# A change to a kernel

A Trainium2 kernel in raw Bass. Each change is traced through the code before it is run; then its result is given, and at the end why.

## The inputs

From the reference program:

~~~python
D_MODEL = 1024
BATCH = 1
SEQ = 512
DEPTH = 2
GRID_W = 64
Q_BLOCK = 128
N_BRANCHES = 4
BRANCH_WIDTH = 256
A_Q_HEADS = 4
A_KV_HEADS = 2
A_HEAD_DIM = 64
ROPE_THETA = 10000.0
SSM_HEADS = 4
SSM_HEAD_DIM = 64
SSM_GROUPS = 2
SSM_STATE = 128
SSM_CONV = 5
SSM_CHUNK = 128
DIFF_HEADS = 4
DIFF_QK_DIM = 32
DIFF_V_DIM = 64
REL_BUCKETS = 32
REL_MAX_DIST = 128
SGU_GROUPS = 4
SGU_GROUP_DIM = 64
SGU_CHUNK = 128
N_EXPERTS = 16
EC_CAPACITY = 2
D_FF_EXPERT = 1024
PLE_DIM = 256
EPS = 1e-6
IN_SIZES = (
    A_Q_HEADS * A_HEAD_DIM, A_KV_HEADS * A_HEAD_DIM, A_KV_HEADS * A_HEAD_DIM,
    SSM_HEADS * SSM_HEAD_DIM, SSM_HEADS * SSM_HEAD_DIM,
    SSM_GROUPS * SSM_STATE, SSM_GROUPS * SSM_STATE, SSM_HEADS, SSM_HEADS,
    DIFF_HEADS * 2 * DIFF_QK_DIM, DIFF_HEADS * 2 * DIFF_QK_DIM, DIFF_HEADS * DIFF_V_DIM,
    2 * SGU_GROUPS * SGU_GROUP_DIM,
)
IN_WIDTH = sum(IN_SIZES)
CONV_CH = SSM_HEADS * SSM_HEAD_DIM + 2 * SSM_GROUPS * SSM_STATE
HEAD_DIM = 64
BLOCK = 128
def setup_inputs(seed=0):
    out = dict(first_inputs(seed))
    for name, value in second_inputs(seed + 1).items():
        if name != "x":
            out[name + "_2"] = value
    return out
def setup_inputs(seed=0):
    import zlib
    import numpy as np
    out = dict(_drawn_inputs(seed))
    spreads = {}
    factors = {'g_qnorm': 8.0,
     'g_knorm': 8.0,
     'd_skip': 3.976,
     'g_sgu': 2.807,
     'b_spatial': 2.767,
     'g_ple': 4.825,
     'norm_g_2': 8.0,
     'b_ada_2': 6.608,
     'sinks_2': 64.0,
     'w_br_a_2': 2.898,
     'w_br_b_2': 2.775}
    for name, (base, spread) in spreads.items():
        noise = np.random.default_rng([zlib.crc32(name.encode()), seed]).standard_normal(out[name].shape)
        drawn = base * np.exp(spread * noise) if base else spread * noise
        out[name] = __import__('jax').numpy.asarray(drawn.astype(out[name].dtype))
    for name, factor in factors.items():
        out[name] = (out[name] * factor).astype(out[name].dtype)
    return out
~~~

## The kernel

This version passes the check below. Parts that the changes do not touch are left out, as marked.

~~~python
from contextlib import ExitStack
import itertools
import math
import numpy as np
import concourse.bass as bass
from concourse import mybir
F32 = mybir.dt.float32
F32R = mybir.dt.float32r
ACT = mybir.ActivationFunctionType
ALU = mybir.AluOpType
AX_X = mybir.AxisListType.X
P = 128
S = 512
# ... lines 14 to 29 left out
SIGNALS = [
# ... lines 31 to 38 left out
    "stage_a", "stage_b", "stage_c", "stage_d", "stage_e", "stage_f", "stage_g", "stage_h", "pool_ready",
    "slab_landed_0", "slab_landed_1", "slab_landed_2", "slab_hi", "slab_lo", "dense_ready", "dense_scalar", "dense_vector", "rotated",
    "relu_used", "side_landed_0", "side_landed_1", "gate_done", "merged_sum", "merged_hi", "x_loaded", "sink_done",
    "stick_logits", "stick_log", "stick_ln", "stick_sums", "stick_subtracted", "stick_copied", "stick_probs", "stick_output", "stick_taken",
# ... lines 43 to 46 left out
        self.bank = 0
# ... lines 48 to 54 left out
class Tally:
    def __init__(self):
        self.counts, self.name, self.value = {}, None, 0
    def add(self, name):
        self.name = name
        self.value = self.counts[name] = self.counts.get(name, 0) + 1
        return 1
def mixer_kernel(nc, a, out):
    with ExitStack() as ctx:
# ... lines 64 to 91 left out
        T = sb("work", [P, 6144])
# ... lines 93 to 99 left out
        PS = ctx.enter_context(nc.psum_tensor("ps", [P, 8, 512], F32))
# ... lines 101 to 121 left out
        def load_constants():
# ... lines 123 to 125 left out
            with nc.Block() as block:
# ... lines 127 to 142 left out
                def _(e):
                    for c in range(2):
                        e.wait_ge(s["stage_c"], c + 1)
                        e.activation(rows[:, c, :], PS[0:4, c, :], ACT.Copy).then_inc(s["stage_b"], 1)
                    e.wait_ge(s["landed_0"], 32)
                    e.activation(ident_once[:, :], ident, ACT.Copy).then_inc(s["hi_ready"], 1)
                    e.activation(neg_lt_once[:, :], neg_lt, ACT.Copy).then_inc(s["hi_ready"], 1)
# ... lines 150 to 159 left out
        def turn_to_float32(e, s, n, scale_col=None, bias_col=None):
            for j in range(n):
# ... lines 162 to 165 left out
                if scale_col is None:
                    ins = e.activation(dst, src, ACT.Copy)
                elif bias_col is None:
                    ins = e.activation(dst, src, ACT.Copy, scale=scale_col[:, j:j + 1])
# ... lines 170 to 172 left out
        def scaled_hi(e, s, n, scale_col):
            for j in range(n):
                e.wait_ge(s["turned"], j + 1)
                e.activation(T_hi[:, j, :], PS[:, j % 4, :], ACT.Copy, scale=scale_col[:, j:j + 1]).then_inc(s["turned_taken_scalar"], 1)
# ... lines 177 to 194 left out
        def norm_stage(loads, scale_col, bias_col=None, experts_of=None, save=False, slabs=None, ple=None):
# ... lines 196 to 198 left out
            with nc.Block() as block:
# ... lines 200 to 219 left out
                def _(e):
                    st = Tally()
                    e.activation(root, ident[:, 0:4], ACT.Sqrt).then_inc(s["scalar_step"], st.add("scalar_step"))
                    for t in range(2):
                        e.wait_ge(s[st.name], st.value)
                        e.activation(junk, X[:, t, :], ACT.Square, accum_out=ssq[:, t:t + 1]).then_inc(s["scalar_step"], st.add("scalar_step"))
                    e.wait_ge(s[st.name], st.value)
                    e.activation(junk[:, 0:1], ssq[:, 0:1], ACT.Copy).then_inc(s["squares_ready"], 1)
# ... lines 228 to 230 left out
                    for t in range(2, NT):
                        e.activation(U[:, t, :], X[:, t, :], ACT.Copy, scale=rstd[:, t:t + 1]).then_inc(s["scaled_by_scalar"], 1)
                    if loads:
                        e.wait_ge(s["inputs_loaded"], 16 * len(loads))
                    if ple is not None:
                        e.wait_ge(slot_loaded[0], EXPERT_LOADS + 16)
                        e.activation(W_hi[:, 0, :], landing[:, 0, :], ACT.Copy).then_inc(s["slab_hi"], 1)
# ... lines 238 to 241 left out
                    if slabs is not None:
                        e.wait_ge(s["slab_landed_0"], 16)
                        e.activation(ring_hi[:, 0, :], ring_land[:, 0, :], ACT.Copy).then_inc(s["slab_hi"], 1)
                @block.vector
                def _(e):
                    st = Tally()
                    for t in range(2, NT):
                        if t > 2:
                            e.wait_ge(s[st.name], st.value)
                        e.tensor_tensor_reduce(squares, X[:, t, :], X[:, t, :], 1.0, 0.0, ALU.mult, ALU.add, ssq[:, t:t + 1]).then_inc(s["vector_step"], st.add("vector_step"))
                    e.wait_ge(s[st.name], st.value)
# ... lines 253 to 279 left out
        def split_hi(e, s, kh, width):
            n = 4 * width
            e.activation(W_hi[:, kh, 0:n], landing[:, kh, 0:n], ACT.Copy).then_inc(s["hi_ready"], 1)
# ... lines 283 to 287 left out
        def rope_tile(e, s, st, step, x, heads, parts, table, t, tmp_a, tmp_b):
# ... lines 289 to 297 left out
            e.wait_ge(s[st.name], st.value)
# ... lines 299 to 305 left out
        def front_stage(l):
# ... lines 307 to 365 left out
            with nc.Block() as block:
# ... lines 367 to 546 left out
                def _(e):
                    st = Tally()
                    def to_hi(q):
# ... lines 550 to 553 left out
                        e.activation(ring_hi[:, q % 3, :], ring_land[:, q % 3, :], ACT.Copy).then_inc(s["slab_hi"], 1)
                    def evict(o):
                        e.wait_ge(s["dense_ready"], step_of_tile(o) + 1)
                        src = PS[:, o % 4, :]
                        t = (o - 6) % 4
                        if o < 6:
                            e.activation(x_pad[:, o, 2:514], src, ACT.Copy).then_inc(s["dense_scalar"], 1)
                        elif o < 10:
                            e.activation(Z[:, t, Z_Z:Z_Z + 256], src[:, 0:256], ACT.Copy, scale=0.5)
                            e.activation(Z[:, t, C_V:C_V + 256], src[:, 256:512], ACT.Copy).then_inc(s["dense_scalar"], 1)
                        elif o < 14:
                            e.activation(Z[:, t, A_QK:A_QK + 512], src, ACT.Copy).then_inc(s["dense_scalar"], 1)
                        elif o < 18:
                            e.activation(Z[:, t, D_UV:D_UV + 512], src, ACT.Copy).then_inc(s["dense_scalar"], 1)
                        else:
                            e.activation(Z[:, o - 18, C_Q:C_Q + 512], src, ACT.Copy).then_inc(s["dense_scalar"], 1)
# ... lines 570 to 579 left out
                    def take_tokens(t):
                        e.wait_ge(s["turned"], t + 1)
                        e.activation(tok[:, t, :], PS[:, 4 + t, :], ACT.Copy).then_inc(s["turned_taken_scalar"], 1)
# ... lines 583 to 587 left out
                    e.activation(dt_hi[:, :, :], dt_land.rearrange("p (k n) -> p k n", k=KD), ACT.Copy).then_inc(s["hi_ready"], 1)
# ... lines 589 to 593 left out
                    e.activation(dt_T, PS[0:8, 7, :], ACT.Copy).then_inc(dt_taken, 1)
                    e.wait_ge(s["inputs_loaded"], 80)
                    e.activation(ea, alog, ACT.Exp).then_inc(s["scalar_step"], st.add("scalar_step"))
                    evict(0)
                    e.wait_ge(s["stage_a"], 1)
                    e.activation(sp, dtx, ACT.Abs).then_inc(s["scalar_step"], st.add("scalar_step"))
                    e.wait_ge(s[st.name], st.value)
                    e.activation(sp, sp, ACT.Exp, scale=-1.0).then_inc(s["scalar_step"], st.add("scalar_step"))
                    e.wait_ge(s[st.name], st.value)
                    e.activation(sp, sp, ACT.Ln, bias=1.0).then_inc(s["stage_b"], 1)
                    evict(1)
                    evict(2)
# ... lines 606 to 608 left out
                    evict(3)
                    for i in range(4):
                        decay_exp(i)
                    evict(4)
# ... lines 613 to 615 left out
                    evict(5)
# ... lines 617 to 625 left out
                    evict(6)
                    for t in range(NT):
                        take_tokens(t)
                    evict(7)
                    evict(8)
                    to_hi(6)
                    evict(9)
# ... lines 633 to 635 left out
                    evict(10)
                    evict(11)
                    to_hi(8)
                    evict(12)
                    square(0)
                    evict(13)
# ... lines 642 to 648 left out
                    for o in range(14, 18):
                        evict(o)
                    e.wait_ge(s["merged_sum"], 3)
                    for o in range(18, 21):
                        evict(o)
                    e.wait_ge(s["merged_sum"], 4)
                    evict(21)
# ... lines 656 to 672 left out
                def _(e):
# ... lines 674 to 687 left out
                    def take_rows(i):
                        d, t = pairs[i]
                        rows = PS[:, 4 + (i + 1) % 4, :].rearrange("p (h n) -> p h n", h=4)
                        last = 0 if d else P - 1
                        e.wait_ge(s["stage_g"], i + 1)
                        inner(e.tensor_copy(r_last[:, d, t, :], rows[:, :, last]))
# ... lines 694 to 774 left out
                    e.tensor_tensor(dtx, PS[:, 6, 0:32].rearrange("p (t c) -> p t c", t=NT), dtb.unsqueeze(1).to_broadcast([P, NT, 8]), ALU.add).then_inc(s["stage_a"], 1)
# ... lines 776 to 846 left out
        def embedding_stage(l):
# ... lines 848 to 850 left out
            with nc.Block() as block:
# ... lines 852 to 895 left out
                def _(e):
# ... lines 897 to 900 left out
                    def add(q):
                        for t in range(NT):
                            d = X[:, t, q * 512:(q + 1) * 512]
                            e.wait_ge(s["exp_done"], NT * q + t + 1)
                            if q:
                                e.wait_ge(s["side_ready"], t + 1)
                            e.tensor_tensor(tmp[:, t, :], sg[:, t, :], PS[:, 4 + t, :], ALU.mult).then_inc(s["gate_used"], st.add("gate_used"))
                            e.wait_ge(s[st.name], st.value)
                            e.tensor_tensor(d, d, tmp[:, t, :], ALU.add).then_inc(s["vector_step"], st.add("vector_step"))
# ... lines 910 to 914 left out
                    e.wait_ge(s[st.name], st.value)
# ... lines 916 to 935 left out
        def route_stage(l):
# ... lines 937 to 944 left out
            with nc.Block() as block:
# ... lines 946 to 952 left out
                def _(e):
# ... lines 954 to 961 left out
                    ins.then_inc(s["stage_a"], 1)
# ... lines 963 to 971 left out
                def _(e):
                    e.wait_ge(s["product_ready"], 1)
                    e.activation(scores_T, PS[0:N_EXP, 3, :], ACT.Copy).then_inc(s["product_taken"], 1)
# ... lines 975 to 977 left out
                    e.activation(aff_T, PS[0:N_EXP, 1, :], ACT.Copy).then_inc(s["stage_e"], 1)
# ... lines 979 to 982 left out
                def _(e):
# ... lines 984 to 987 left out
                    e.wait_ge(s["stage_a"], 1)
                    scores = PS[:, 0, 0:NT * N_EXP].rearrange("p (t n) -> p t n", t=NT)
                    e.tensor_reduce(mx, scores, AX_X, ALU.max).then_inc(s["vector_step"], st.add("vector_step"))
                    e.wait_ge(s[st.name], st.value)
# ... lines 992 to 994 left out
                    e.wait_ge(s[st.name], st.value)
                    e.reciprocal(inv, sm).then_inc(s["vector_step"], st.add("vector_step"))
                    e.wait_ge(s[st.name], st.value)
# ... lines 998 to 1000 left out
                    for _r in range(CAP // 8):
                        e.wait_ge(s[st.name], st.value)
                        e.max(top, left).then_inc(s["vector_step"], st.add("vector_step"))
                        e.wait_ge(s[st.name], st.value)
                        e.match_replace(left, top, left, -1.0).then_inc(s["vector_step"], st.add("vector_step"))
                    e.wait_ge(s[st.name], st.value)
                    e.tensor_scalar(mask, left, 0.0, None, ALU.is_lt).then_inc(s["vector_step"], st.add("vector_step"))
                    e.wait_ge(s[st.name], st.value)
                    e.wait_ge(s["pool_ready"], 1)
                    e.tensor_tensor_scan(rank, ones_row, mask, 0.0, ALU.mult, ALU.add).then_inc(s["vector_step"], st.add("vector_step"))
                    e.wait_ge(s[st.name], st.value)
                    e.tensor_tensor(rank, rank, mask, ALU.mult).then_inc(s["vector_step"], st.add("vector_step"))
                    e.wait_ge(s[st.name], st.value)
# ... lines 1014 to 1016 left out
                    e.wait_ge(s[st.name], st.value)
                    choose(e, 0).then_inc(s["vector_step"], st.add("vector_step"))
                    e.wait_ge(s[st.name], st.value)
        def expert_stage(l, gain_col):
# ... lines 1021 to 1026 left out
            with nc.Block() as block:
# ... lines 1028 to 1044 left out
                def _(e):
                    def gather(i):
                        for k in range(KD):
# ... lines 1048 to 1050 left out
                            if k % 4 == 3:
                                ins.then_inc(s["stage_a"], 1)
                    def pair(i2, par, last):
# ... lines 1054 to 1085 left out
                        if not last:
# ... lines 1087 to 1104 left out
                def _(e):
                    with e.Fori(0, n_pairs) as i:
                        e.wait_ge(s["rotated"], i + 1)
                        e.activation(spread[:, :], PS[:, 4, :], ACT.Copy).then_inc(s["output_ready"], 1)
# ... lines 1109 to 1111 left out
                        e.activation(hid_T[:, 0:512], PS[:, 6, :], ACT.Copy).then_inc(s["stage_f"], 1)
                        e.wait_ge(s["weights_free"], i * 12 + 12)
                        e.wait_ge(s["pool_ready"], i + 1)
                        e.activation(result_hi[:, :, :], PS[:, 4:6, :], ACT.Copy, scale=slot_weight).then_inc(s["output_taken"], 1)
                @block.vector
                def _(e):
                    def take_gathered(i):
                        for b in range(2):
                            e.wait_ge(s["stage_a"], i * 2 + (b + 1))
                            e.tensor_tensor(xe[:, 4 * b:4 * b + 4, :], PS[:, 6 + b, :].rearrange("p (k n) -> p k n", k=4),
                                            gain_col[:, 4 * b:4 * b + 4].unsqueeze(2).to_broadcast([P, 4, P]), ALU.mult).then_inc(s["stage_b"], 1)
                    def pair(i, last):
# ... lines 1124 to 1127 left out
                        if not last:
# ... lines 1129 to 1138 left out
                        if not last:
# ... lines 1140 to 1142 left out
                            d = X[:, t, half * 512:(half + 1) * 512]
                            e.wait_ge(s["side_ready"], i * 8 + (q + 1))
                            e.tensor_tensor(d, d, PS[:, q % 4, :], ALU.add).then_inc(s["stage_h"], 1)
                    take_gathered(0)
                    with e.Fori(0, n_pairs - 1) as i:
                        pair(i, False)
                    pair(n_pairs - 1, True)
        modulation_cols, shift_col, scale_col2 = small[:, 136:152], small[:, 136:144], small[:, 144:152]
        sink_row = small[:, 176:184]
        BRT2 = R[:, 0:6144].rearrange("p (k n) -> p k n", k=12)
        def layer2_stage(l):
            s = signals.stage()
            Xf = X[:, :, :].rearrange("p t d -> p (t d)")
            def tiles(ap, n):
                return ap.rearrange("p (c n) -> p c n", c=n)
            cq_T, ck_T, cv = tiles(Zr[:, 0:2048], 4), tiles(Zr[:, 2048:4096], 4), tiles(Zr[:, 4096:6144], NT)
            aq_T, ak_T, av = cq_T, ck_T, cv
            bq_T, bk_T, bv = tiles(Xf[:, 0:2048], 4), Xf[:, 2048:2560], tiles(Xf[:, 2560:3072], NT)
            iq_T, ik_T = tiles(R[:, 6144:7168], 2), R[:, 7168:7680]
            side = R[:, 6144:7168].rearrange("p (b k n) -> p b k n", b=2, k=4)
            keep = {1: Xf[:, 3072:3328], 2: Zr[:, 10240:10624], 3: Zr[:, 10624:11136]}
            ikw, bv_T, rot = Zr[:, 6144:6656], Zr[:, 6656:7168], [Zr[:, 7168:7680], Xf[:, 3584:4096]]
            dup_rot = Zr[:, 10624:11136]
            th = tiles(Zr[:, 7680:8704], 2)
            ln, wt = tiles(T[:, 0:2560], 2), tiles(T[:, 2560:5120], 2)
            relu = tiles(T[:, 5120:6144], 2)
            sg = tiles(T[:, 5120:6144], 2)
            Pr, Sl, PT = tiles(T[:, 0:2048], 4), tiles(T[:, 2048:4096], 4), tiles(T[:, 4096:5120], 2)
            row_out, tmp_out = T[:, 0:1024], T[:, 1024:1536].rearrange("p (b n) -> p b n", b=2)
            nmax, rsum, rinv, extra, mx = (small[:, 64 * i + 192:64 * i + 256] for i in range(5))
            top = small[:, 0:8]
            iw = small[:, 8:24].rearrange("p (t h) -> p t h", t=NT)
            landed = [s["slab_landed_0"], s["slab_landed_1"], s["slab_landed_2"]]
            side_landed = [s["side_landed_0"], s["side_landed_1"]]
            steps, ready, silus = [], {}, []
            counts = {"dense_scalar": 0, "dense_vector": 0, "rotated": 0}
            def counted(name):
                counts[name] += 1
                return name, counts[name]
            def step(kind, taker, gives=None, **kw):
                taken = counted("dense_scalar" if taker == "S" else "dense_vector")
                if kind == "silu":
                    kw["sigmoid"] = counted("dense_scalar")[1]
                    kw["n"] = len(silus)
                    kw["before"] = silus[-2] if len(silus) >= 2 else None
                    silus.append(taken[1])
                steps.append(dict(kind=kind, taken=taken, by=taker, **kw))
                if kind in ("rope", "dup_add"):
                    taken = counted("rotated")
                    steps[-1]["rotated"] = taken[1]
                if gives is not None:
                    ready[gives] = taken
                    given_at[gives] = len(steps) - 1
                return len(steps) - 1
            given_at, slab_cols = {}, []
            def weights(cols):
                slab_cols.append(cols)
                return len(slab_cols) - 1
            def copy_pair(name, first, dst, by, scale=1.0):
                q = weights(name)
                for h in range(2):
                    step("copy", by[h], (name, first + h), slab=q, half=h, dst=dst[:, first + h, :], rows=P, scale=scale)
            def silu(k, q, h):
                step("silu", "V", ("silu", k), slab=q, half=h, dst=BRT2[:, k, :], rows=P)
            def token_quarter(name, half, dst, by):
                q = weights(name)
                for t in range(NT):
# ... lines 1210 to 1276 left out
            stops = [(h * head + at, what, h) for h in range(8) for at, what in ((0, "logits"), (0, "front"), (67, "logs"), (150, "sums"), (167, "subtract"), (200, "back"))]
# ... lines 1278 to 1366 left out
            z_ps = flat[:, 1024:2304]
# ... lines 1368 to 1388 left out
            with nc.Block() as block:
# ... lines 1390 to 1420 left out
                def _(e):
# ... lines 1422 to 1480 left out
                    def logits(h):
# ... lines 1482 to 1486 left out
                        for kb in (0, 1, 3, 2):
                            e.matmul(z_ps[:, cols(kb, kb)], ck_T[r0:r0 + 64, p, kb * P:(kb + 1) * P], cq_T[r0:r0 + 64, p, kb * P:], start=kb != 3, stop=False, skip_group_check=True)
                        for kb in (0, 1, 3, 2):
                            first = cols(kb, kb).start
                            ins = e.matmul(z_ps[:, first:first + P], ident_once[:, :], neg_lt_once[:, :], start=False, stop=True, skip_group_check=True)
                        ins.then_inc(s["stick_logits"], 1)
                    def sums(h):
                        e.wait_ge(s["stick_ln"], h + 1)
                        for kb in (0, 1, 3, 2):
                            for jb in range(kb, NT):
                                ins = e.matmul(z_ps[:, cols(kb, jb)], minus_tri if jb == kb else minus_ones, ln[:, h % 2, cols(jb, jb)], start=jb == kb, stop=jb == NT - 1)
                        ins.then_inc(s["stick_sums"], 1)
                    def weigh(h):
# ... lines 1500 to 1505 left out
                        for kb in range(NT):
                            ins = e.matmul(PS[r0:r0 + 64, 7, kb * P:], cv[:, kb, h * 64:(h + 1) * 64], wt[:, h % 2, cols(kb, kb)], start=kb == 0, stop=kb == NT - 1)
                        ins.then_inc(s["stick_output"], 1)
# ... lines 1509 to 1565 left out
                def _(e):
                    st_ = Tally()
                    evicted, last = set(), -1
                    def to_hi(q):
# ... lines 1570 to 1573 left out
                        e.activation(ring_hi[:, q % 3, :], ring_land[:, q % 3, :], ACT.Copy).then_inc(s["slab_hi"], 1)
                    def merged_to_hi(c):
                        e.wait_ge(s["gate_done"], KD + c + 1)
                        e.activation(merged2_hi[:, c, :], merged2[:, c, :], ACT.Copy, scale=0.5).then_inc(s["merged_hi"], 1)
                    def dense(i):
                        if i in starts and starts[i] + 1 < slabs:
                            to_hi(starts[i] + 1)
                        evict(i - 1)
                    def evict(i):
                        if i < 0 or i in evicted:
                            return
                        evicted.add(i)
                        st = steps[i]
                        kind, b = st["kind"], bank_of[i]
                        if kind not in ("silu", "gate") and st["by"] != "S":
                            return
                        e.wait_ge(s["dense_ready"], made[i])
                        if kind == "copy":
                            e.activation(st["dst"], PS[0:st["rows"], b, :], ACT.Copy, scale=st["scale"]).then_inc(s["dense_scalar"], 1)
                        elif kind == "tok":
                            e.activation(st["dst"], PS[:, b, 0:256], ACT.Copy).then_inc(s["dense_scalar"], 1)
                        elif kind == "turn_bv":
                            e.activation(bv, PS[:, b, :].rearrange("p (t n) -> p t n", t=NT), ACT.Copy).then_inc(s["dense_scalar"], 1)
                        elif kind == "silu":
                            if st["before"] is not None:
                                e.wait_ge(s["dense_vector"], st["before"])
                            e.activation(th[:, st["n"] % 2, :], PS[:, b, :], ACT.Tanh, scale=0.5).then_inc(s["dense_scalar"], 1)
                        elif kind == "dots":
                            j, n = st["j"], (st["t"] + 1) * P
                            if j >= 2:
                                e.wait_ge(s["relu_used"], j - 1)
                            e.activation(relu[:, j % 2, 0:n], PS[:, b, 0:n], ACT.Relu).then_inc(s["dense_scalar"], 1)
                        elif kind == "gate":
                            g = st["g"]
                            if 2 <= g < KD + 2:
                                e.wait_ge(s["gate_used"], g - 1)
                            elif g >= KD + 2:
                                e.wait_ge(s["gate_done"], g - 1 - KD)
                            e.activation(sg[:, g % 2, :], PS[:, b, :], ACT.Tanh, scale=0.5).then_inc(s["dense_scalar"], 1)
                            if g > 16:
                                merged_to_hi(g - 17)
# ... lines 1615 to 1629 stand in the diff
                        e.activation(v, v, ACT.Ln, bias=1.0).then_inc(s["stick_log"], 1)
                    def back(h):
                        e.wait_ge(s["stick_subtracted"], h + 1)
                        e.activation(wt[:, h % 2, :], wt[:, h % 2, :], ACT.Exp).then_inc(s["stick_probs"], 1)
                    def attend(j):
                        def exps(x):
                            job = jobs[x]
                            n = width(x)
                            if x == 0:
                                e.wait_ge(s["inputs_loaded"], 16)
                            for hh in range(2):
                                u = unit(x, hh)
                                if x >= 2:
                                    e.wait_ge(s["probs_turned"], u - 3)
                                e.wait_ge(s["max_ready"], u + 1)
                                e.activation(Pr[:, u % 4, 0:n], Sl[:, u % 4, 0:n], ACT.Exp, bias=nmax[:, u:u + 1], accum_out=rsum[:, u:u + 1]).then_inc(s["exp_done"], 1)
                                if job["sinks"] is not None:
                                    h = job["sinks"][hh]
                                    e.activation(extra[:, u:u + 1], sink_row[:, h:h + 1], ACT.Exp, bias=nmax[:, u:u + 1]).then_inc(s["sink_done"], 1)
                        def take_probs(x):
                            n = width(x)
                            for hh in range(2):
                                u = unit(x, hh)
                                e.wait_ge(s["probs_turned"], u + 1)
                                if x:
                                    e.wait_ge(s["output_ready"], x)
                                e.activation(PT[:, hh, 0:n], PS[:, 4 + hh, 0:n], ACT.Copy).then_inc(s["probs_turned_taken"], 1)
                        if 1 <= j < J + 1:
                            exps(j - 1)
                        if 2 <= j < J + 2:
                            take_probs(j - 2)
                    for what, n in order:
                        if what == "dense":
                            dense(n)
                            last = n
                        elif what == "front":
                            evict(last)
                            front(n)
                        elif what == "back":
                            evict(last)
# ... lines 1670 to 1673 left out
                def _(e):
                    st_ = Tally()
                    evicted, last = set(), -1
# ... lines 1677 to 1682 left out
                    def inner(ins):
                        ins.then_inc(s["vector_step"], st_.add("vector_step"))
                    def dense(i):
                        if i in starts and starts[i] + 1 < slabs:
                            to_lo(starts[i] + 1)
                        evict(i - 1)
                    def evict(i):
# ... lines 1690 to 1696 left out
                        if kind == "rope":
# ... lines 1698 to 1701 left out
                            e.wait_ge(s[st_.name], st_.value)
# ... lines 1703 to 1729 left out
                            e.wait_ge(s[ready[("iw",)][0]], ready[("iw",)][1])
                            if j:
                                e.wait_ge(s["relu_used"], j)
                            if h == 0:
                                e.tensor_scalar(keep[t], relu[:, j % 2, 0:n], iw[:, t, 0:1], None, ALU.mult).then_inc(s["relu_used"], 1)
                            else:
                                e.scalar_tensor_tensor(keep[t], relu[:, j % 2, 0:n], iw[:, t, h:h + 1], keep[t], ALU.mult, ALU.add).then_inc(s["relu_used"], 1)
                            if h == 3:
                                e.wait_ge(s["relu_used"], j + 1)
                                inner(e.tensor_tensor(keep[t][:, t * P:n], keep[t][:, t * P:n], neg_ge, ALU.add))
                        elif kind == "gate":
                            g, n, c = st["g"], st["n"], st["c"]
                            e.wait_ge(s["dense_scalar"], st["taken"][1])
                            e.wait_ge(s["side_ready"], g + 1)
                            if g < KD:
                                e.scalar_tensor_tensor(merged2[:, c, :], sg[:, g % 2, :], 1.0, PS[:, 7, :], ALU.add, ALU.mult).then_inc(s["gate_used"], 1)
                                return
                            e.scalar_tensor_tensor(sg[:, g % 2, :], sg[:, g % 2, :], 1.0, PS[:, 7, :], ALU.add, ALU.mult).then_inc(s["gate_used"], 1)
                            if g > 16:
                                merged_to_lo(g - 17)
                            e.wait_ge(s["gate_used"], g + 1)
                            if g >= 2 * KD:
                                e.wait_ge(s["gate_done"], g + 1 - 2 * KD)
                            e.tensor_tensor(merged2[:, c, :], merged2[:, c, :], sg[:, g % 2, :], ALU.add).then_inc(s["gate_done"], 1)
                            if g == 23:
                                merged_to_lo(7)
                        elif kind == "out":
                            t, c = st["t"], slice((st["i"] // 4) * 256, (st["i"] // 4 + 1) * 256)
                            if st["i"] == 0:
                                e.wait_ge(s["x_loaded"], 32)
# ... lines 1760 to 1767 stand in the diff
                        e.wait_ge(s["stick_sums"], h + 1)
                        e.tensor_tensor(wt[:, h % 2, :], wt[:, h % 2, :], z_ps, ALU.add).then_inc(s["stick_subtracted"], 1)
                    def gate_stick(h):
                        r0 = 64 * (h % 2)
                        e.wait_ge(s["stick_output"], h + 1)
                        await_tile(e, ("silu", 8 + h // 2))
                        d = BRT2[r0:r0 + 64, 8 + h // 2, :]
                        e.scalar_tensor_tensor(d, d, 0.5, PS[r0:r0 + 64, 7, :], ALU.mult, ALU.mult).then_inc(s["stick_taken"], 1)
                    def attend(j, early):
                        def finish(x):
                            e.wait_ge(s["output_ready"], x + 1)
                            await_tile(e, ("silu", jobs[x]["tile"]))
                            d = BRT2[:, jobs[x]["tile"], :]
                            e.scalar_tensor_tensor(d, d, 0.5, PS[:, 6, :], ALU.mult, ALU.mult).then_inc(s["output_taken"], 1)
                        def normalize(x):
                            n = width(x)
                            u = unit(x, 0)
                            two = slice(u, u + 2)
                            e.wait_ge(s["exp_done"], u + 2)
                            total = rsum
                            if jobs[x]["sinks"] is not None:
                                e.wait_ge(s["sink_done"], u + 2)
                                inner(e.tensor_tensor(mx[:, two], rsum[:, two], extra[:, two], ALU.add))
                                e.wait_ge(s[st_.name], st_.value)
                                total = mx
                            inner(e.reciprocal(rinv[:, two], total[:, two]))
                            e.wait_ge(s[st_.name], st_.value)
                            for hh in range(2):
                                e.tensor_scalar(Pr[:, (u + hh) % 4, 0:n], Pr[:, (u + hh) % 4, 0:n], rinv[:, u + hh:u + hh + 1], None, ALU.mult).then_inc(s["probs_ready"], 1)
                        def maxima(x):
# ... lines 1798 to 1802 left out
                            if x >= 16:
                                e.wait_ge(s[st_.name], st_.value)
# ... lines 1805 to 1809 left out
                            for hh in range(2):
                                col = slice(u + hh, u + hh + 1)
                                e.wait_ge(s["logits_taken"], u + hh + 1)
                                if job["sinks"] is None:
                                    e.tensor_reduce(nmax[:, col], Sl[:, (u + hh) % 4, 0:n], AX_X, ALU.max, negate=True).then_inc(s["max_ready"], 1)
                                else:
                                    h = job["sinks"][hh]
                                    inner(e.tensor_reduce(mx[:, col], Sl[:, (u + hh) % 4, 0:n], AX_X, ALU.max))
                                    e.wait_ge(s[st_.name], st_.value)
                                    e.tensor_scalar(nmax[:, col], mx[:, col], sink_row[:, h:h + 1], -1.0, ALU.max, ALU.mult).then_inc(s["max_ready"], 1)
                        if early:
                            if 2 <= j < J + 2:
                                normalize(j - 2)
                            return
                        if 4 <= j and (j - 4) % 4 == 3 and j - 4 < J:
                            finish(j - 4)
                        if 1 <= j < J + 1:
                            maxima(j - 1)
                    def pick(r):
                        t, first = rounds[r]
                        v = keep[t]
                        for _r in range(2):
                            e.wait_ge(s[st_.name], st_.value)
                            inner(e.max(top, v))
                            e.wait_ge(s[st_.name], st_.value)
                            inner(e.match_replace(v, top, v, TAKEN))
                        if first + 2 == P // 8:
                            e.wait_ge(s[st_.name], st_.value)
                            inner(e.tensor_scalar(v, v, -2e38, NEG, ALU.is_gt, ALU.mult))
                    for what, n in order_vector:
# ... lines 1840 to 1845 stand in the diff
                            after_logs(n)
                        elif what == "subtract":
                            evict(last)
                            subtract(n)
                        elif what == "weigh":
                            gate_stick(n - 1)
                            gate_stick(n)
                        elif what in ("attend", "normalize"):
                            attend(n, what == "normalize")
                        elif what == "rounds":
                            pick(n)
                    dense(len(steps))
                    e.wait_ge(s[st_.name], st_.value)
        late_branch = (1, 3, 0, 2)
        def late_slab(l, q):
            return a["w_branch_gate"][l, 4 * late_branch[q // 4] + q % 4, :, :] if q < 16 else a["w_out"][l, q - 16, :, :]
        def late_stage(l):
            s = signals.stage()
            Z = z_view(IN1)
            BRT = R[:, 0:4096].rearrange("p (k n) -> p k n", k=8)
            sums = X[:, :, :].rearrange("p t d -> p (t d)").rearrange("p (c n) -> p c n", c=KD)
            def tiles(ap, n):
                return ap.rearrange("p (c n) -> p c n", c=n)
            QK, Pr, PT, sg = tiles(T[:, 0:2048], 4), tiles(T[:, 2048:4096], 4), tiles(T[:, 4096:5120], 2), tiles(T[:, 5120:6144], 2)
            side = rope_T[:, :, :].rearrange("p c (k n) -> p c k n", k=2)
            wide = [Z[:, t, 1024:1536] for t in range(NT)]
            qk_gain, sq, rope, turn_tmp = tiles(T[:, 2048:2432], 6), T[:, 2432:2816], T[:, 2816:3328].rearrange("p (c t n) -> p c t n", c=2, t=NT), T[:, 3328:3712]
            ws, wst = tiles(T[:, 4096:4608], 4), tiles(T[:, 4608:5120], 4)
            residual = [R[:, 4096 + D * t:4096 + D * (t + 1)] for t in range(3)] + [T[:, 0:D]]
            junk, sgu_gain = Z[:, 0, 512:768], Z[:, 1, 512:768]
# ... lines 1876 to 1930 left out
            turn(("q", 0), A_QK, QK[:, 0, :], "S", after=("stage_a", NT))
# ... lines 1932 to 1975 left out
            with nc.Block() as block:
# ... lines 1977 to 2115 left out
                def _(e):
                    st_ = Tally()
                    evicted, last = set(), -1
                    def to_hi(q):
# ... lines 2120 to 2123 left out
                        e.activation(ring_hi[:, q % 3, :], ring_land[:, q % 3, :], ACT.Copy).then_inc(s["slab_hi"], 1)
                    def merged_to_hi(c):
                        e.wait_ge(s["merged_sum"], c + 1)
                        e.activation(merged_hi[:, c, :], sums[:, c, :], ACT.Copy, scale=0.5).then_inc(s["merged_hi"], 1)
                    def evict(i):
                        if i < 0 or i in evicted:
                            return
                        evicted.add(i)
                        st = steps[i]
                        if st["by"] != "S":
                            return
                        e.wait_ge(s["dense_ready"], i + 1)
                        if st["kind"] == "turn":
                            e.activation(st["dst"], PS[:, i % 2, :], ACT.Copy).then_inc(s["dense_scalar"], 1)
                        else:
                            g = st["g"]
                            if g >= 2:
                                e.wait_ge(s["gate_done"], g - 1)
                            e.activation(sg[:, g % 2, :], PS[:, i % 2, :], ACT.Tanh, scale=0.5).then_inc(s["dense_scalar"], 1)
                            if g > 24:
                                merged_to_hi(g - 25)
                            if g == 31:
                                merged_to_hi(7)
                    def dense(i):
                        if i in starts and starts[i] + 1 < slabs:
                            to_hi(starts[i] + 1)
                        evict(i - 1)
                    def attend(j):
# ... lines 2152 to 2161 left out
                        def take_probs(x):
                            if x < 8:
                                for hh in range(2):
# ... lines 2165 to 2167 left out
                                    e.activation(PT[:, hh, :], PS[:, 4 + hh, :], ACT.Copy).then_inc(s["probs_turned_taken"], 1)
# ... lines 2169 to 2171 left out
                            e.activation(PT[:, x % 2, :], PS[:, 4 + x % 2, :], ACT.Copy).then_inc(s["probs_turned_taken"], 1)
# ... lines 2173 to 2180 left out
                    for what, n in order:
                        if what == "dense":
                            dense(n)
                            last = n
# ... lines 2185 to 2188 left out
                        elif what == "gelu_b":
                            evict(last)
# ... lines 2191 to 2204 left out
                        elif what == "diff_a":
                            evict(last)
                            root(o_root, o_var, 3)
                @block.vector
                def _(e):
                    st_ = Tally()
                    evicted, last = set(), -1
                    def inner(ins):
                        ins.then_inc(s["vector_step"], st_.add("vector_step"))
                    def after_inner():
                        e.wait_ge(s[st_.name], st_.value)
# ... lines 2216 to 2221 left out
                    def evict(i):
                        if i < 0 or i in evicted:
                            return
                        evicted.add(i)
                        st = steps[i]
                        kind, b = st["kind"], i % 2
                        if kind == "gate":
                            g, c = st["g"], st["c"]
                            v = sg[:, g % 2, :]
                            e.wait_ge(s["dense_scalar"], st["taken"][1])
                            e.wait_ge(s["side_ready"], g + 1)
                            if g < KD:
                                e.scalar_tensor_tensor(sums[:, c, :], v, 1.0, PS[:, 7, :], ALU.add, ALU.mult).then_inc(s["gate_used"], 1)
                                e.wait_ge(s["gate_used"], g + 1)
                                e.sem_inc(s["gate_done"], 1)
                                return
                            e.scalar_tensor_tensor(v, v, 1.0, PS[:, 7, :], ALU.add, ALU.mult).then_inc(s["gate_used"], 1)
                            if g > 24:
                                merged_to_lo(g - 25)
                            e.wait_ge(s["gate_used"], g + 1)
                            e.tensor_tensor(sums[:, c, :], sums[:, c, :], v, ALU.add).then_inc(s["gate_done"], 1)
                            if g >= 24:
                                e.wait_ge(s["gate_done"], g + 1)
                                e.sem_inc(s["merged_sum"], 1)
                            if g == 31:
                                merged_to_lo(7)
                            return
                        if st["by"] != "V":
                            return
                        e.wait_ge(s["dense_ready"], i + 1)
                        if kind == "turn":
                            e.tensor_copy(st["dst"], PS[:, b, :]).then_inc(s["dense_vector"], 1)
                        elif kind == "spatial":
                            g = st["g"]
                            u = Z[:, :, D_UV + g * 64:D_UV + (g + 1) * 64]
                            e.scalar_tensor_tensor(u, PS[:, b, 0:256].rearrange("p (t n) -> p t n", t=NT), bs[:, g:g + 1], u, ALU.add, ALU.mult).then_inc(s["dense_vector"], 1)
                        else:
                            cols = slice((st["i"] // 4) * 256, (st["i"] // 4 + 1) * 256)
                            if st["i"] == 0:
                                e.wait_ge(s["x_loaded"], 16 * NT)
                            e.tensor_tensor(X[:, st["t"], cols], residual[st["t"]][:, cols], PS[:, b, 0:256], ALU.add).then_inc(s["dense_vector"], 1)
                    def dense(i):
                        if i in starts and starts[i] + 1 < slabs:
                            to_lo(starts[i] + 1)
                        evict(i - 1)
# ... lines 2267 to 2320 left out
                    def qk_scale(t):
# ... lines 2322 to 2327 left out
                        rope_tile(e, s, st_, "vector_step", qk, 6, 2, rope, t, sq, turn_tmp)
                        after_inner()
                        e.sem_inc(s["stage_a"], 1)
# ... lines 2331 to 2338 left out
                    for what, n in order:
                        if what == "dense":
                            dense(n)
                            last = n
# ... lines 2343 to 2406 left out
        def row_norm_stage(gain_name, store):
# ... lines 2408 to 2411 left out
            with nc.Block() as block:
                @block.sync
                def _(e):
# ... lines 2415 to 2419 left out
                    if store:
                        for t in range(NT):
                            e.wait_ge(s["stage_a"], t + 1)
# ... lines 2423 to 2425 left out
                def _(e):
                    st = Tally()
                    for t in range(NT):
                        if t:
                            e.wait_ge(s[st.name], st.value)
# ... lines 2431 to 2434 left out
                def _(e):
# ... lines 2436 to 2441 left out
                    for t in range(NT):
                        e.scalar_tensor_tensor(X[:, t, :], X[:, t, :], rstd[:, t:t + 1], gain, ALU.mult, ALU.mult).then_inc(s["stage_a"], 1)
                    e.wait_ge(s["stage_a"], NT)
# ... lines 2445 to 2506 left out
def kernel(**inputs):
# ... lines 2508 to 2562 left out
    for name, value in laid.items():
        arr = _np.ascontiguousarray(value)
# ... lines 2565 to 2570 left out
~~~

## The check

Each version is built for the chip and then run in the instruction-level simulator with its race detector on. The run must end, and the outputs must be finite and agree with the reference within bounds. A version can fail by a data race, a semaphore race, a deadlock, NaN or inf, wrong values, a read of memory that it has not written, or a refusal by the build. The simulator fills memory that was never written with NaN and refuses most reads of bytes that still belong to an earlier tile.

## Change 1, to the kernel above

~~~diff
--- before.py
+++ after.py
@@ -1615,15 +1615,12 @@
                             if g == 23:
                                 merged_to_hi(7)
                     def front(h):
-                        e.wait_ge(s["stick_logits"], h + 1)
+                        e.preload_act_table_set("natural_log_exp_and_others")
                         v = ln[:, h % 2, :]
                         if h >= 2:
                             e.wait_ge(s["stick_sums"], h - 1)
-                            e.wait_ge(s["stick_output"], h - 1)
-                        z = wt[:, h % 2, :]
-                        e.activation(z, z_ps, ACT.Copy).then_inc(s["stick_copied"], 1)
-                        e.wait_ge(s["stick_copied"], h + 1)
-                        e.activation(v, z, ACT.Abs).then_inc(s["scalar_step"], st_.add("scalar_step"))
+                        e.wait_ge(s["stick_logits"], h + 1)
+                        e.activation(v, z_ps, ACT.Abs).then_inc(s["scalar_step"], st_.add("scalar_step"))
                         e.wait_ge(s[st_.name], st_.value)
                         e.activation(v, v, ACT.Exp, scale=-1.0).then_inc(s["scalar_step"], st_.add("scalar_step"))
                         e.wait_ge(s[st_.name], st_.value)
@@ -1760,8 +1757,14 @@
                             e.tensor_tensor(tmp_out[:, i % 2, :], PS[:, b, 0:256], row_out[:, c], ALU.mult).then_inc(s["dense_vector"], 1)
                             e.wait_ge(s["dense_vector"], st["taken"][1])
                             inner(e.tensor_tensor(X[:, t, c], X[:, t, c], tmp_out[:, i % 2, :], ALU.add))
+                    def copy_logits(h):
+                        if h >= 2:
+                            e.wait_ge(s["stick_output"], h - 1)
+                        e.wait_ge(s["stick_logits"], h + 1)
+                        e.tensor_copy(wt[:, h % 2, :], z_ps).then_inc(s["stick_copied"], 1)
                     def after_logs(h):
                         v = ln[:, h % 2, :]
+                        e.wait_ge(s["stick_copied"], h + 1)
                         e.wait_ge(s["stick_log"], h + 1)
                         e.scalar_tensor_tensor(v, wt[:, h % 2, :], 0.0, v, ALU.max, ALU.add).then_inc(s["stick_ln"], 1)
                     def subtract(h):
@@ -1840,6 +1843,9 @@
                         if what == "dense":
                             dense(n)
                             last = n
+                        elif what == "front":
+                            evict(last)
+                            copy_logits(n)
                         elif what == "logs":
                             if n >= 2:
                                 gate_stick(n - 2)
~~~

### Trace

1. Hunks in order.
 - `front(h)`: adds a table preload, drops the ScalarE copy of `z_ps` into `wt`, drops the waits on `stick_output` and `stick_copied`, and points `Abs` at `z_ps` instead of `wt`. Touched: `ln`, `z_ps`, `stick_logits`, `stick_sums`, `scalar_step`.
 - `copy_logits(h)`: new on VectorE, copies `z_ps` to `wt[:, h % 2, :]`, waits on `stick_output` and `stick_logits`, increments `stick_copied`.
 - `after_logs(h)`: gains a wait on `stick_copied`.
 - Vector dispatch: gains a `"front"` arm that runs `evict(last)` and then `copy_logits(n)`.

2. The preload. Is the set right for what follows? `front` runs `Abs`, `Exp`, `Ln`. The Trainium skill's ScalarE activation page puts exp and ln together in `natural_log_exp_and_others` and lists abs as filler in every set. No buffer is written by it. The builder's definition of the method is not printed, so its acceptance cannot be read off.

3. `ln` in `front`. At h=0 and h=1 there is no guard, and each half is fresh. At h=2, `v = ln[:, 0, :]` was last read by `sums(0)`; `e.wait_ge(s["stick_sums"], h - 1)` asks for 1, which `sums(0)` posts. At h=7 it asks for 6, posted by `sums(5)`, the last reader of half 1. `after_logs(h-2)` wrote that half before `sums(h-2)` through `stick_ln`. The in-place `Exp` and `Ln` keep their waits.

4. `wt` in `copy_logits`. At h=2 the half 0 was read by `weigh(0)`, whose final matmul posts `stick_output` = 1; the wait asks for h-1 = 1. At h=7 it asks for 6, from `weigh(5)`, half 1. The earlier `Exp` of `back(h-2)` on the same half precedes that matmul through `stick_probs`, provided `weigh` waits on it in lines 1500 to 1505, which are left out. The removed scalar wait therefore moved along with the write it protected.

5. `stick_copied`. The only printed incrementer is now the VectorE copy, one per head, values 1 to 8. `after_logs(h)` waits h+1 before reading `wt`, which closes the same-engine read-after-write. `subtract(h)` follows on VectorE after `stick_sums`, hence after `stick_ln`.

6. Could `sums(h)` overwrite `z_ps` while either reader is running? `sums` waits `stick_ln` = h+1, posted by `after_logs(h)`, which waited for both `stick_copied` = h+1 and `stick_log` = h+1. The latter follows `Abs` through the `scalar_step` waits. Both readers are finished by then.

7. Deadlock. For h=2 the VectorE queue stops at `copy_logits(2)` until `weigh(0)` is done. `gate_stick(0)` comes later, at `"logs"` with n=2. `weigh(0)` needs `stick_probs`, given by `back(0)` on ScalarE after `subtract(0)`, already past at position 167 of head 0. The old ScalarE waited at the same stop. `evict(last)` ahead of the copy matches the scalar side's eviction before `front`. Whether `order_vector` holds `"front"` items is in left-out lines; without them `after_logs(0)` would wait forever. `stops` does list `"front"`.

8. Operand rules. `tensor_copy` on VectorE takes one fp32 PSUM input and writes SBUF, which is legal. `z_ps = flat[:, 1024:2304]` is 1280 columns. If `flat` is the flattened `PS` with 512 columns per bank, this is banks 2, 3 and half of 4. The existing `subtract` already reads the full view on VectorE.

9. Which instructions read `z_ps` between logits and sums? ScalarE: `e.wait_ge(s["stick_logits"], h + 1)` then `e.activation(v, z_ps, ACT.Abs)`. VectorE: `e.wait_ge(s["stick_logits"], h + 1)` then `e.tensor_copy(wt[:, h % 2, :], z_ps)`. Is one held behind the other? `stick_copied` is waited on only by VectorE in printed code, and `stick_log` only after the copy has been issued. At h=0 both queues are released by the same increment to 1, with both streams starting at column 1024, bank 2, on all 128 partitions. At h=2 and h=7 the relation is the same.

10. Does read against read matter? The skill's PSUM page says ScalarE and VectorE reads of one bank and quadrant overlapping raise `PSUM_COLLISION`, with reads against reads included, and colliding readers return wrong data. Formerly one engine did the copy and `Abs` then read SBUF, so this pair is new. No line closes it.

11. Weighing. Buffer reuse, semaphore values and table choice close on printed lines, apart from the wait of `weigh` in lines 1500 to 1505, `order_vector` and the preload's builder check. The unordered PSUM pair stands from head 0. The forecast is a bank conflict between the scalar `Abs` and the vector copy; the remaining doubt is whether the race detector reports two reads.

Verdict before the run: it fails with a data race (chance of passing: 37 in 100).

### Result

The version failed with a data race.

~~~text
PsumBankConflict: PSUM bank conflict (core 0): Activation READ(ps) and the earlier DVE READ(ps) both use PSUM bank 2, partitions 0-31, and nothing orders them: the earlier instruction is DVE instruction #1672 and engine Activation is only synchronized with DVE instructions through #1671.
Prior Instruction I-12274 : DVE TensorCopy wait:S[stick_logits_0]>=1 out=[dt.float32@work_set+2560:[[6144, 128], [1, 1280]]] in=[dt.float32@ps_set+1024:[[4096, 128], [1, 1280]]]  update:S[stick_copied_0]++1
Current Instruction I-11488 : ACT Activation wait:S[stick_logits_0]>=1 out=[dt.float32@work_set:[[6144, 128], [1, 1280]]] in=[dt.float32@ps_set+1024:[[4096, 128], [1, 1280]], 0, 1, 0] func=ActivationFunctionType.Abs  update:S[scalar_step_0]++1
~~~

## Trying a fix

Steps 9 and 10 found it: DVE `tensor_copy` I-12274 and ACT `Abs` I-11488 both wait only `stick_logits_0` >= 1 and read `ps` bank 2, partitions 0-31. Since `stick_copied` already marks the copy's completion, `front` must wait for `h + 1` of it before `Abs`.

~~~diff
--- before.py
+++ after.py
@@ -1621,4 +1621,5 @@
                             e.wait_ge(s["stick_sums"], h - 1)
                         e.wait_ge(s["stick_logits"], h + 1)
+                        e.wait_ge(s["stick_copied"], h + 1)
                         e.activation(v, z_ps, ACT.Abs).then_inc(s["scalar_step"], st_.add("scalar_step"))
                         e.wait_ge(s[st_.name], st_.value)
~~~

The new wait places every `Abs` after the VectorE copy of the same head, over all banks of `z_ps`. The count is h + 1, with one increment per head. The new risk is a cycle if VectorE, before `copy_logits(h)`, needs ScalarE work placed after `front(h)`; `evict(last)` precedes both, and the `stick_output` wait matches the old scalar one. The left-out building of `order_vector` leaves some doubt, but a pass is likely. Chance of passing: 88 in 100.

The patched version passed the check.

The run confirms that the wait on `stick_copied` orders the two reads and that the builder's orders leave no cycle; the patched version was not run on a chip. The patch cures the fault and keeps the copy on VectorE. It gives up the overlap of the copy with `Abs`. The other place to mend is `copy_logits(h)`, which could wait for a count posted by `Abs`. The table preload was not tested alone.

## Why change 1 failed

The rule comes from the message and from the Trainium skill's PSUM page: two engines on one bank and 32-partition quadrant must be ordered, reads against reads included. In the earlier passing kernel ScalarE made both passes over the logits: its copy posted `stick_copied`, ScalarE waited for it, and `Abs` then read `wt` in SBUF.

A run on a chip would be harmed if the streams overlap: the page reports `PSUM_COLLISION` and wrong data for ScalarE-read with VectorE-read. This kernel on a chip: not run.

The trace in hindsight. The forecast was right, and steps 9 and 10 decided it. The result settles the doubt in step 11, since the detector does report two reads; it also confirms the start column that step 8 took for `z_ps`, with an offset of 1024 in `ps_set`. Step 7 left open whether `order_vector` holds `"front"` items; the copy appears as a DVE instruction, so they are there. The preload of step 2 was built. The lines of `weigh` that step 4 needed remain unprinted. The patched version keeps these parts unchanged.

To carry over. When a change brings a second engine to a PSUM bank and 32-partition quadrant that another engine accesses, as when a copy out of PSUM moves to a second engine, check that the two accesses are ordered, because read against read is a conflict too.
